# A change to a kernel

A Trainium2 kernel in raw Bass. Each change is traced through the code before it is run; then its result is given, and at the end why.

## The inputs

From the reference program:

~~~python
D_MODEL = 2048
BATCH = 1
SEQ = 256
DEPTH = 1
HEAD_DIM = 64
Q_BLOCK = 128
A_GROUPS = ((128, 1), (512, 4), (2048, 16))
A_HEADS_PER_GROUP = 4
A_HEADS = A_HEADS_PER_GROUP * len(A_GROUPS)
B_HEADS = 8
B_KV_HEADS = 2
B_WINDOW = 128
C_HEADS = 12
C_KV_HEADS = 2
CMP_BLOCK = 32
CMP_STRIDE = 16
CMP_HIDDEN = 256
SLC_BLOCK = 64
SLC_TOPK = 16
C_WINDOW = 512
N_BRANCHES = 3
D_FF = 5632
RMS_EPS = 1e-6
NEG_INF = -1e30
A_OUT = A_HEADS_PER_GROUP * HEAD_DIM
B_OUT = B_HEADS * HEAD_DIM
C_OUT = C_HEADS * HEAD_DIM
A_QKV_COLS = 3 * A_HEADS * HEAD_DIM
B_Q_COLS = B_HEADS * HEAD_DIM
B_KV_COLS = 2 * B_KV_HEADS * HEAD_DIM
C_Q_COLS = C_HEADS * HEAD_DIM
C_KV_COLS = 6 * C_KV_HEADS * HEAD_DIM
C_GATE_COLS = 3 * C_HEADS
GATE_COLS = N_BRANCHES * D_MODEL
IN_COLS = A_QKV_COLS + B_Q_COLS + B_KV_COLS + C_Q_COLS + C_KV_COLS + C_GATE_COLS + GATE_COLS
DEPTH_2 = 2
GRID_W = 64
D_MIX = D_MODEL
N_MIXERS = 4
D_GROUP = D_MIX // N_MIXERS
N_NA_HEADS = D_GROUP // HEAD_DIM
def setup_inputs(seed=0):
    out = dict(first_inputs(seed))
    for name, value in second_inputs(seed + 1).items():
        if name != "x":
            out[name + "_2"] = value
    return out
def setup_inputs(seed=0):
    import zlib
    import numpy as np
    out = dict(_drawn_inputs(seed))
    spreads = {}
    factors = {'qk_gain': 3.149,
     'sinks': 8.0,
     'cmp_pos': 8.0,
     'ffn2_norm': 2.83,
     'norm_g_2': 8.0,
     'b_ada_2': 7.006,
     'na_rel_bias_2': 8.0,
     'conv_b_2': 8.0,
     'conv_ln_g_2': 8.0,
     'conv_ln_b_2': 8.0,
     'final_g_2': 5.523}
    for name, (base, spread) in spreads.items():
        noise = np.random.default_rng([zlib.crc32(name.encode()), seed]).standard_normal(out[name].shape)
        drawn = base * np.exp(spread * noise) if base else spread * noise
        out[name] = __import__('jax').numpy.asarray(drawn.astype(out[name].dtype))
    for name, factor in factors.items():
        out[name] = (out[name] * factor).astype(out[name].dtype)
    return out
~~~

## The kernel

This version passes the check below. Parts that the changes do not touch are left out, as marked.

~~~python
from contextlib import ExitStack
from math import prod
import numpy as np
import concourse.bass as bass
from concourse import mybir
F32 = mybir.dt.float32
F32R = mybir.dt.float32r
ALU = mybir.AluOpType
ACT = mybir.ActivationFunctionType
AXX = mybir.AxisListType.X
P = 128
S = 256
TT = S // P
D = 2048
DC = D // P
FF = 5632
FC = FF // P
DH = 64
EPS = 1e-6
W2 = 2 * P
KC = 4
SLAB = KC * W2
RING = 4
SPLIT_FFN, SPLIT_MIX = 4, 3
WN, WK = 512, 2
DOWN = FC // WK
PARTS = ((0, 6), (6, 11))
ACT_CHUNKS = 4 * max(j1 - j0 for j0, j1 in PARTS)
NCMP, CMP_STRIDE, CMP_END = 15, 16, 31
TAPS = 31
SHIFT = 16
SQUARE = 32
GU_GROUPS, DOWN_GROUPS = FF // WN, D // WN
GU_SLABS = 16 * GU_GROUPS
FFN_SLABS, FFN_GROUPS = GU_SLABS + DOWN * DOWN_GROUPS, GU_GROUPS + len(PARTS) * DOWN_GROUPS
PART_DOWN = [2 * (j1 - j0) for j0, j1 in PARTS]
def part_of(j):
    return next(p for p, (j0, j1) in enumerate(PARTS) if j0 <= j < j1)
def gu_at(j):
    return 16 * j + DOWN_GROUPS * sum(PART_DOWN[:part_of(j)])
# ... lines 41 to 46 left out
PROJ, GATES, BRANCH, OUTG = 18, 24, 24, D // WN
BR_SLABS = 4 + 8 + 16
MIX_SLABS = 4 * PROJ + 1 + 8 + 4 * GATES + BR_SLABS + 8 * OUTG
# ... lines 50 to 52 left out
S_F1, S_MIX = 0, FFN_SLABS
S_F2 = S_MIX + MIX_SLABS
# ... lines 55 to 64 left out
    for first, runs in ((G_F1, ffn), (G_MIX, [-MIX_GROUPS]), (G_F2, ffn), (G_LAY[0], [-LAY_GROUPS]), (G_LAY[1], [-LAY_GROUPS])):
        start = 1 - pairs[-1] if pairs else 0
        for n in runs:
            pairs += [1 - start] * n if n > 0 else [(start + i) % 2 for i in range(-n)]
    return pairs
# ... lines 70 to 83 stand in the diff
    return S_MIX + 4 * p + 2 * min(max(p - CMP_P0, 0), CMP_STEPS)
S_CG = proj_at(PROJ)
S_GATES = S_CG + 1
CGW = DH
NORMED = {1: (0, 2, 0), 2: (2, 2, 0), 3: (4, 2, 0), 4: (6, 2, 1), 5: (8, 2, 1), 6: (10, 2, 1),
# ... lines 89 to 137 left out
    half = DH // 2
# ... lines 139 to 170 left out
AT = 2 * SLAB
SILU = AT + 2 * FC * S
ACTS = ACT_CHUNKS * S
ADA_RING = SILU + 2 * WN
ADA_ACC = ADA_RING + 2 * SLAB
# ... lines 176 to 203 left out
ODD = LT2 + 768
LATE_AT = SILU
UN = max(DIST + MIX_END - BASE_END, ADA_ACC + 2 * WN)
LNX = LPT
# ... lines 208 to 214 stand in the diff
assert RES + TT * D <= LSQ
assert LATE_AT + CONST_COLS - MIX_END <= UN
RAW_GROUPS = 2
XW = S + 2
# ... lines 219 to 223 left out
assert RAW + 2 * DC * XW <= UPAD and RAW + (2 * DC - 4) * XW <= DIAG
# ... lines 225 to 227 left out
    def mark(self, *key):
        key = key[0] if len(key) == 1 else key
        self.n += 1
        self.marks[key] = self.n
        return self.handle, 1
    def after(self, *key):
        key = key[0] if len(key) == 1 else key
        return self.handle, self.marks[key] if self.final else 1
def build(nc, a, out, const, marks, final):
    ctx = ExitStack()
    with ctx:
# ... lines 239 to 242 left out
        def sem(name):
            return ctx.enter_context(nc.semaphore(name))
        def signal(name):
            return Signal(sem(name), marks.setdefault(name, {}), final)
        x = sb("x_res", [P, TT, D])
        hx_at = nc.sbuf_base
        hx = sbr("h_split", [P, 2, DC, S])
        kcs = sb("kcs", [P, 3, NCMP])
        stage = sb("stage", [P, RING, SLAB])
# ... lines 252 to 259 left out
        rstd = sb("rstd", [P, 6, TT])
# ... lines 261 to 273 left out
        arena = sb("arena", [P, arena_pad + SHIFT + 3 * 2 * SLAB + UN])
        arena_at = nc.sbuf_base - (SHIFT + 3 * 2 * SLAB + UN) * 4
        h_plain = nc.alloc_sbuf_tensor_at("h_plain", [P, 2, DC, S], F32, offset=hx_at)
        def over(name, shape, dtype, at):
            return nc.alloc_sbuf_tensor_at(name, shape, dtype, offset=arena_at + 4 * at)
        ws = over("split_slabs", [P, SPLIT_FFN, 2, SLAB], F32R, 0)
        narrow_ws = over("narrow_split_slabs", [P, SPLIT_MIX, 2, SLAB], F32R, SHIFT)
        u_at = SHIFT + 3 * 2 * SLAB
        U = over("U", [P, UN], F32, u_at)
# ... lines 283 to 288 stand in the diff
        raw_last = over("raw_split_last", [P, XW], F32R, u_at + SILU)
        shift_out = sb("shift_out", [P, 2])
        norm_split = over("norm_split", [P, 2, 2, 2 * S], F32R, u_at + LEB)
        osp = over("heads_split", [P, 12, 2, S], F32R, u_at + OSP)
        msp = over("merged_split", [P, 2, DC, S], F32R, u_at + MSP)
        ps = ctx.enter_context(nc.psum_tensor("ps", [P, 8, 512], F32))
        def u(start, *shape):
            v = U[0:shape[0], start:start + prod(shape[1:])]
            if len(shape) == 3:
                v = v.rearrange("p (a b) -> p a b", a=shape[1])
            if len(shape) == 4:
                v = v.rearrange("p (a b c) -> p a b c", a=shape[1], b=shape[2])
            return v
        def cst(name, rows=P):
            lo, hi = CONST[name]
            if hi <= BASE_END:
                return base[0:rows, lo:hi]
            at = DIST + lo - BASE_END if hi <= MIX_END else LATE_AT + lo - MIX_END
            return U[0:rows, at:at + hi - lo]
# ... lines 308 to 314 stand in the diff
        yrs = u(YRS, P, S)
        merged = u(GT, P, 48, S)
        qk, vn = u(QK, P, 25, S), u(VN, P, TT, 9, P)
        oT = u(OT, P, 4, S)
        probs_at = [u(EB, P, EW[0]), u(EB + EW[0], P, EW[1])]
# ... lines 320 to 338 left out
        ident_in, const_in, gain_in, par_in, mix_in, late_in, small_in, final_in, out_done = (sem(n) for n in (
            "ident_in", "const_in", "gain_in", "par_in", "mix_in", "late_in", "small_in", "final_in", "out_done"))
        bias_sp, bias_pool, partner_in = sem("bias_sp"), sem("bias_pool"), sem("partner_in")
        gate_row_in, gate_in = sem("gate_row_in"), sem("gate_in")
        gate_row = nc.dram_tensor("gate_row", (2, D), F32, kind="Internal").ap()
        x_in = [sem(f"x_in{b}") for b in range(4)]
        x_first = sem("x_first")
        slab_in = [sem(f"slab_in{k}") for k in range(RING)]
        ada_in = [sem(f"ada_in{k}") for k in range(2)]
        slab_done = sem("slab_done")
        evacuated = sem("evacuated")
        silu_done = sem("silu_done")
# ... lines 351 to 356 stand in the diff
        joined = signal("raw_parts_joined")
        token_half, x_half, gained = (signal(n) for n in ("token_half", "x_half", "h_gained"))
        h_ready, turned, squared, mean_done, root_done, rstd_ready, scaled, rounded = (signal(n) for n in (
            "h_ready", "x_turned", "squared", "mean_done", "root_done", "rstd_ready", "scaled", "rounded"))
# ... lines 361 to 365 left out
        vec_out = signal("vector_results")
# ... lines 367 to 372 left out
        plain = set()
# ... lines 374 to 405 left out
        def stream():
# ... lines 407 to 437 left out
            for l in range(2):
# ... lines 439 to 446 left out
                for p, q0, q1 in OUT_ORDER:
                    wide_slabs(a["w_out_2"][l], p * WN, q0, q1)
        stream()
        assert len(slabs) == S_END
        loaded, _count = [], [0] * RING
        for n, parts in enumerate(slabs):
            _count[n % RING] += 16 * len(parts)
            loaded.append(_count[n % RING])
        out_slabs = {n for l in range(2) for n in range(S_LAY[l] + LAY_SLABS - 8 * OUTG, S_LAY[l] + LAY_SLABS)}
        in_wide_ring = lambda n: n < S_MIX or S_F2 <= n < S_LAY[0] or n in out_slabs
        stage_starts = (S_F1, S_F2 - 8 * OUTG, S_F2, S_LAY[0] + LAY_SLABS - 8 * OUTG, S_END - 8 * OUTG)
# ... lines 458 to 463 stand in the diff
        by_vector |= {S_LAY[l] + LAY_SLABS - 8 * OUTG + k for l in range(2) for k in (0, 1, 3)}
        nth, nth_pool, nth_vec, slot, before, _user, _k = {}, {}, {}, {}, {}, {}, 0
        last_branch = S_F2 - 8 * OUTG - 1
        for n in range(len(slabs)):
            if n in (S_F1, S_MIX, S_F2, S_LAY[0], min(out_slabs), S_LAY[1] + LAY_SLABS - 8 * OUTG):
# ... lines 469 to 471 left out
            if n in plain:
                continue
            ring_n = SPLIT_FFN if n < S_MIX or S_F2 <= n < S_LAY[0] else SPLIT_MIX
# ... lines 475 to 481 left out
            before[n] = _user.get(slot[n])
            if n >= S_MIX and _k < _new + ring_n:
                before[n] = max(_old.get(slot[n], 0), _old.get(slot[n] + _side, 0))
            if n == S_F2 + 3:
                before[n] = max(before[n], last_branch)
            _user[slot[n]] = _last = n
            _k += 1
        def slab_loaded(n):
            return slab_in[n % RING], loaded[n]
# ... lines 491 to 497 stand in the diff
            return sum(prod(dst.shape[1:]) * dst.shape[0] for dst, _ in slabs[n]) // P
        def acc(g):
            return ps[:, 2 * PAIR[g], :]
        def acc2(g):
            return ps[:, 2 * PAIR[g]:2 * PAIR[g] + 2, :]
        def gate_acc(f):
            return 1 - PAIR[(G_F1, G_F2)[f]]
# ... lines 505 to 614 left out
        def _(sp):
# ... lines 616 to 673 left out
            for l in range(2):
                for n in range(S_LAY[l], S_LAY[l] + LAY_SLABS):
                    load(n)
                    k = n - S_LAY[l] - 6
                    if k == 0:
                        sp.wait_ge(*(h_ready.after("cat", 0, 2) if l else rstd_ready.after(3)))
# ... lines 680 to 689 left out
                    if l == 1 and n == S_LAY[l] + 4 * PIECE + 16:
                        sp.wait_ge(*h_ready.after("cat", 1, 2))
# ... lines 692 to 698 left out
            for k in (2, 3, 4):
                store(k, vec_out.after("res", k))
            sp.wait_ge(out_done, 16 * len(FINAL_PARTS))
        @block.gpsimd
# ... lines 703 to 709 stand in the diff
                m0, m1 = 4 * b, 4 * b + 4
                if (l, b) == (0, 3):
                    m1 = DC - 1
                    nc.gpsimd.tensor_tensor(plain_h[:, m1, :], raw_part(l, 0, m1)[:, 0:S].bitcast(F32), raw_part(l, 1, m1)[:, 0:S].bitcast(F32), ALU.add
                                            ).then_inc(*joined.mark(l, "last"))
                lo_at = raw_views[l][2]
                parts = [raw_views[l][0][:, at + m0 * XW:at + m1 * XW].rearrange("p (c w) -> p c w", c=m1 - m0)[:, :, 0:S].bitcast(F32) for at in (0, lo_at)]
                nc.gpsimd.tensor_tensor(plain_h[:, m0:m1, :], parts[0], parts[1], ALU.add).then_inc(*joined.mark(l, b))
            for n in range(S_END):
                for l in range(2):
                    if n == S_LAY[l] + 2:
                        pool.wait_ge(slab_done, S_LAY[l])
# ... lines 722 to 724 left out
                if n == S_MIX + 8:
                    pool.wait_ge(slab_done, S_MIX)
# ... lines 727 to 730 left out
                if n == S_LAY[0] + MASKED:
                    pool.wait_ge(slab_done, S_LAY[0])
# ... lines 733 to 737 left out
                for l in range(2):
                    if n == S_LAY[l] + MASKED:
                        pool.wait_ge(*gained.after(3 + l, 3, 1))
                        if l == 1:
                            pool.wait_ge(*h_ready.after("cat", 0, 2))
# ... lines 743 to 748 left out
                        for k in range(4):
                            nc.gpsimd.tensor_tensor(nbias[:, 2 * k:2 * k + 2], bias_windows(k), mask, ALU.add).then_inc(*pool_out.mark(l, k))
        @block.tensor
        def _(pe):
# ... lines 753 to 760 left out
            def split_passes(bank, n, moving, first, last, chunks=KC, width=W2, col0=0, outs=2):
# ... lines 762 to 770 left out
                for c in range(outs):
                    for kk in range(chunks):
                        at = col0 + c * P
                        ins = mm(bank[:, c * S:(c + 1) * S], w[1][:, kk, at:at + P], moving(kk, 0),
                                 start=False, stop=last and c == outs - 1 and kk == chunks - 1)
                return ins
            def value_passes(bank, n, k):
# ... lines 778 to 785 left out
                for T in range(TT):
                    for kk in range(KC):
                        ins = mm(bank[:, T * W2:(T + 1) * W2], hx[:, 0, KC * k + kk, T * P:(T + 1) * P], w[1][:, kk, :],
# ... lines 789 to 808 left out
            def head_gates(g, n):
# ... lines 810 to 816 left out
                for kk in range(DC):
                    ins = mm(acc(g)[0:CGW, 0:S], w[1][:, kk, :], hx[:, 0, kk, :], start=False, stop=kk == DC - 1)
# ... lines 819 to 851 left out
            def first_product(g, n, r):
                def passes(k, which, i, first=False, last=False):
                    w = slab_part(n + k, which).rearrange("p (c w) -> p c w", c=KC)
                    for c in range(2):
                        for kk in range(KC):
                            ins = mm(acc(g)[:, c * S:(c + 1) * S], w[:, kk, c * P:(c + 1) * P], hx[:, i, KC * k + kk, :],
                                     start=first and c == 0 and kk == 0, stop=last and c == 1 and kk == KC - 1)
                    return ins
                def high(k):
                    pe.wait_ge(hi_done, nth[n + k])
                    pe.wait_ge(*rounded.after(r, k, 1))
                    passes(k, 0, 0, first=k == 0)
                    pe.wait_ge(*slab_split(n + k))
                    passes(k, 1, 0)
                def low(k):
                    pe.wait_ge(*h_ready.after(r, k))
                    passes(k, 0, 1, last=k == 3).then_inc(slab_done, 1)
# ... lines 869 to 874 left out
            def wide_passes(pair, n, stationary, first, last):
                w = [slab_part(n, i).rearrange("p (c w) -> p c w", c=WK) for i in range(2)]
                pe.wait_ge(hi_done, nth[n])
                for kk in range(WK):
                    for T in range(TT):
                        for i in range(2):
                            mm(ps[:, 2 * pair + T, :], stationary(kk, i)[:, T * P:(T + 1) * P], w[0][:, kk, :],
                               start=first and kk == 0 and i == 0, stop=False)
                pe.wait_ge(*slab_split(n))
                for kk in range(WK):
                    for T in range(TT):
# ... lines 886 to 891 stand in the diff
                    for kk in range(WK):
                        for T in range(TT):
                            ins = mm(ps[:, 2 * pair + T, :], hx[:, k, kk, T * P:(T + 1) * P], w[i][:, kk, :],
                                     start=first and kk == 0, stop=False)
                    return ins
                pe.wait_ge(hi_done, nth[n])
# ... lines 898 to 900 left out
                pe.wait_ge(*h_ready.after(0, 0, "first"))
                sweep(0, 1)
                pe.wait_ge(*slab_split(n))
                sweep(1, 0).then_inc(slab_done, 1)
            def last_passes(pair, n, stationary, r):
                w = [slab_part(n, i).rearrange("p (c w) -> p c w", c=WK) for i in range(2)]
                pe.wait_ge(hi_done, nth[n])
                for T in range(TT):
# ... lines 909 to 911 left out
                    if T == 0:
                        pe.wait_ge(*slab_split(n))
                    for kk in range(WK):
                        ins = mm(ps[:, 2 * pair + T, :], stationary(kk, 0)[:, T * P:(T + 1) * P], w[1][:, kk, :],
                                 start=False, stop=kk == WK - 1)
                    ins.then_inc(*(token_half.mark(r) if T == 0 else (slab_done, 1)))
            def tail_passes(pair, n, stationary, r):
                for T in range(TT):
                    for k in range(TAIL):
                        w = [slab_part(n + k, i).rearrange("p (c w) -> p c w", c=WK) for i in range(2)]
                        if T == 0:
                            pe.wait_ge(hi_done, nth[n + k])
# ... lines 924 to 926 left out
                        if T == 0:
                            pe.wait_ge(*slab_split(n + k))
                        for kk in range(WK):
                            ins = mm(ps[:, 2 * pair + T, :], stationary(k, kk, 0)[:, T * P:(T + 1) * P], w[1][:, kk, :],
                                     start=False, stop=k == TAIL - 1 and kk == WK - 1)
                        if T == 1:
                            ins.then_inc(slab_done, 1)
                        elif k == TAIL - 1:
                            ins.then_inc(*token_half.mark(r))
            def turn_x(r, b):
                if r > 0 and b > 0:
                    pe.wait_ge(*h_ready.after(r, b - 1))
                if r == 0 and b > 1:
                    pe.wait_ge(*h_ready.after(r, b - 2))
# ... lines 941 to 951 left out
            def ada_fold(f):
                pe.wait_ge(const_in, 16)
                pe.wait_ge(ada_summed, ADA_GROUPS * (f + 1))
                mm(ps[:, 4, 0:16 * ADA_GROUPS], fold, ada_sums, start=True, stop=True).then_inc(ada_folded, 1)
            def ffn(f, s0, g0, r):
                def between(i):
                    if i == ADA_AT[-1] + ADA_FOLD:
                        ada_fold(f)
                def gate_and_up(j):
                    for side in range(2):
                        g = g0 + up_group(j)
                        if side == 0 and j not in (PARTS[0][0], PARTS[1][0]):
                            pe.wait_ge(silu_done, GU_GROUPS * f + j)
                        elif g > 0:
                            pe.wait_ge(evacuated, g if side else g - 1)
                        for q in range(8):
                            n = s0 + gu_at(j) + 8 * side + q
                            if (f, j, side, q) == (0, 0, 0, 0):
                                opening_passes(gate_acc(f), n)
# ... lines 971 to 976 stand in the diff
                            if (f, j, side, q) == (0, 0, 1, 5):
                                turn_late_params()
                            if (f, j, side, q) == (1, 0, 0, 1):
                                turn_x(2, 3)
                            between(n - s0)
                def down(part):
                    s1, g1, per, last_j = s0 + down_at(part), g0 + down_group(part), PART_DOWN[part], GU_GROUPS * f + PARTS[part][1]
                    for d in range(DOWN_GROUPS):
                        if d == 0:
                            pe.wait_ge(silu_done, last_j)
# ... lines 987 to 1240 left out
            for l in range(2):
# ... lines 1242 to 1322 left out
                for p, q0, q1 in OUT_ORDER:
                    if q0 == 0:
                        pe.wait_ge(evacuated, g + p - 1)
                    for q in range(q0, q1):
                        if p == 0 and q in (0, 4, 6):
                            pe.wait_ge(*h_ready.after("cat", l, {0: 0, 4: 1, 6: 2}[q]))
# ... lines 1329 to 1342 left out
        def _(act):
            fn = nc.scalar.activation
            def chained(ins, *key):
                ins.then_inc(*act_out.mark(*key))
                act.wait_ge(*act_out.after(*key))
            act.dma_start(base[:, 0:P], const[:, 0:P]).then_inc(ident_in, 16)
            for b in range(4):
                cols = slice(b * WN, (b + 1) * WN)
# ... lines 1351 to 1354 left out
            nc.scalar.preload_act_table_set("silu_and_others")
            cursor = [0]
            def rounded_part(n):
                return fn(slab_part(n, 0, size(n)), stage[:, n % RING, 0:size(n)], ACT.Copy)
# ... lines 1359 to 1365 stand in the diff
                        rounded_part(m).then_inc(hi_done, 1)
                    cursor[0] += 1
            square_n = [0]
            def squares(r, b, tokens=range(TT)):
                if b == 3 and 0 in tokens:
                    nc.scalar.preload_act_table_set("sqrt_and_others")
                for T in tokens:
                    if r > 0 and b == 3 and T == 0:
                        act.wait_ge(*x_half.after(r))
                    elif r > 0:
# ... lines 1376 to 1382 left out
            def rstd_of(r):
                act.wait_ge(*mean_done.after(r))
                fn(root[:, r % 2, :], meansq[:, r % 2, :], ACT.Sqrt, bias=eps, scale=1.0 / D).then_inc(*root_done.mark(r))
# ... lines 1386 to 1399 left out
            def shift_h(r, b, shift):
                act.wait_ge(*scaled.after(r, b))
                act.wait_ge(slab_done, S_LAY[r - 3] + 4 * RAW_GROUPS - 4 + b + 1)
                for c in range(4):
                    m = 4 * b + c
                    last = fn(hx[:, 0, m, :], plain_h[:, m, :], ACT.Identity, bias=shift[:, m:m + 1])
                    if c % 2:
                        last.then_inc(*gained.mark(r, b, c // 2))
            def silu(f, j, s0, r):
                act.wait_ge(slab_done, s0 + gu_at(j) + 8)
                act.wait_ge(*rstd_ready.after(r))
                if f + j > 0:
                    act.wait_ge(act_turned, GU_GROUPS * f + j)
# ... lines 1413 to 1418 stand in the diff
                for k in range(2):
                    fn(ats[:, 0, (at + 2 * k) * S:(at + 2 * k + 2) * S], ps[:, 6 + k, :], ACT.Copy).then_inc(act_hi, 1)
            def late_params():
                act.wait_ge(small_in, SMALL)
                fn(lgt[:, 0, :], logit[:, :, :].rearrange("p a b -> p (a b)"), ACT.Abs).then_inc(*act_out.mark("labs"))
                act.wait_ge(*act_out.after("labs"))
                fn(lgt[:, 1, :], lgt[:, 0, :], ACT.Exp, scale=-1.0).then_inc(*act_out.mark("lexp"))
                act.wait_ge(*vec_out.after("par", 2))
                fn(cact[:, :], pcol("c_2", 0, DC), ACT.Silu).then_inc(*act_out.mark("cact"))
            def ffn_act(f, s0, g0, r):
                def gate_and_up(j):
                    for q in range(16):
                        round_upto(s0 + gu_at(j) + q)
# ... lines 1432 to 1436 left out
                            squares(2, 3)
                        if (f, j, q) == (1, 0, 7):
                            rstd_of(2)
                        if (f, j, q) == (0, 0, 8):
# ... lines 1441 to 1448 stand in the diff
                    per, last = PART_DOWN[part], part == len(PARTS) - 1
                    for i in range(per * DOWN_GROUPS):
                        round_upto(s0 + down_at(part) + i)
                        if i == 8:
                            round_act(f, PARTS[part][1] - 1)
# ... lines 1454 to 1691 left out
        def _(dve):
            v = nc.vector
            def chained(ins, *key):
                ins.then_inc(*vec_out.mark(*key))
                dve.wait_ge(*vec_out.after(*key))
# ... lines 1697 to 1702 left out
                chained(v.tensor_scalar(half, meansq[:, r % 2, :], -0.5 / D, -0.5 * EPS, ALU.mult, ALU.add), "half", r)
# ... lines 1704 to 1708 left out
            def finish(T):
# ... lines 1710 to 1713 left out
                chained(v.tensor_scalar(half, mean_T, -0.5 / D, -0.5 * EPS, ALU.mult, ALU.add), "half", 5, T)
# ... lines 1715 to 1719 left out
                for k, (t, lo, hi) in enumerate(FINAL_PARTS):
                    if t == T and k not in (1, 5):
                        part = u(RES, P, TT, D)[:, T, lo:hi]
# ... lines 1723 to 1733 left out
            def turn_block(r, b, a, ks=range(P // SQUARE)):
                tokens, cols = slice(a * SQUARE, (a + 1) * SQUARE), slice(b * WN, (b + 1) * WN)
# ... lines 1736 to 1739 left out
                for k in ks:
                    part = slice(k * SQUARE, (k + 1) * SQUARE)
# ... lines 1742 to 1764 left out
            def scale_h(l, b):
# ... lines 1766 to 1768 left out
                part, spread = plain_h[:, 4 * b:4 * b + 4, :], ps[:, 5, 0:S].unsqueeze(1).broadcast_to([P, 4, S])
                v.tensor_tensor(part, part, spread, ALU.mult).then_inc(*scaled.mark(3 + l, b))
            def rest_shifted(l, b):
# ... lines 1772 to 1776 left out
                last.then_inc(*h_ready.mark(3 + l, b))
            def norm_mix():
# ... lines 1779 to 1784 left out
                v.tensor_scalar(half_rstd[:, :], rstd[:, 1, :], 0.5, None, ALU.mult).then_inc(*vec_out.mark("half_rstd"))
# ... lines 1786 to 1807 left out
            def slab_lo(n):
                if n in by_vector:
                    dve.wait_ge(hi_done, nth[n])
                    v.tensor_tensor(slab_part(n, 1), stage[:, n % RING, :], slab_part(n, 0).bitcast(F32), ALU.subtract).then_inc(lo_vec, 1)
            def ada(f, m):
                b, k = m // 8, m % 8
# ... lines 1814 to 1820 stand in the diff
                    dve.wait_ge(ada_load, ADA_LOADS * f + m)
                    ins = v.scalar_tensor_tensor(total, w[:, 0, :], cact[:, 2 * k:2 * k + 1], total, ALU.mult, ALU.add)
                ins.then_inc(ada_step, 1)
                dve.wait_ge(ada_step, ADA_LOADS * f + m + 1)
                sums = ada_total if k == 7 else total
                v.scalar_tensor_tensor(sums, w[:, 1, :], cact[:, 2 * k + 1:2 * k + 2], total, ALU.mult, ALU.add).then_inc(ada_load, 1)
                if k == 7:
                    dve.wait_ge(ada_load, ADA_LOADS * f + m + 1)
                    v.transpose(total, ada_total).then_inc(ada_turned, 1)
                    dve.wait_ge(ada_turned, ADA_GROUPS * f + b + 1)
                    v.reduce_sum(ada_sums[:, 16 * b:16 * b + 16], total.rearrange("p (i r) -> p i r", r=SQUARE), AXX).then_inc(ada_summed, 1)
# ... lines 1832 to 1838 left out
            def ffn_vec(f, s0, g0, r):
                def gated(j):
                    at = GU_GROUPS * f + j
                    dve.wait_ge(slab_done, s0 + gu_at(j) + 16)
                    dve.wait_ge(silu_done, at + 1)
# ... lines 1844 to 1847 left out
                def turn_act(j, a):
                    rows = slice(a * SQUARE, (a + 1) * SQUARE)
                    src = u(SILU, P, TT, WN).rearrange("p t (c w) -> p t c w", c=4)
                    dst = ps[:, 6:8, :].rearrange("p k (c t s) -> p t (k c) s", c=2, t=TT)
                    if a == 0:
                        dve.wait_ge(evacuated, g0 + up_group(j) + 1)
                    for b in range(P // SQUARE):
                        turned_rows = slice(b * SQUARE, (b + 1) * SQUARE)
                        last = v.transpose(dst[turned_rows, :, :, rows], src[rows, :, :, turned_rows])
                    if a == P // SQUARE - 1:
                        last.then_inc(act_turned, 1)
                def rest_act(j):
                    at, first = GU_GROUPS * f + j, 4 * (j - PARTS[part_of(j)][0])
                    for k in range(2):
                        part = slice((first + 2 * k) * S, (first + 2 * k + 2) * S)
# ... lines 1863 to 1869 stand in the diff
                        if ADA_AT[m] == i:
                            ada(f, m)
                def residual(p, d):
                    xs, sums, done = x[:, :, d * WN:(d + 1) * WN], acc2(g0 + down_group(p) + d), s0 + down_at(p) + PART_DOWN[p] * (d + 1)
                    if (p, d) != (len(PARTS) - 1, DOWN_GROUPS - 1):
                        dve.wait_ge(slab_done, done)
                        v.scalar_tensor_tensor(xs, sums, 0.5, xs, ALU.mult, ALU.add).then_inc(evacuated, 1)
                    else:
                        dve.wait_ge(*token_half.after(r + 1))
                        v.scalar_tensor_tensor(xs[:, 0], sums[:, 0], 0.5, xs[:, 0], ALU.mult, ALU.add).then_inc(*x_half.mark(r + 1))
                        dve.wait_ge(slab_done, done)
                        v.scalar_tensor_tensor(xs[:, 1], sums[:, 1], 0.5, xs[:, 1], ALU.mult, ALU.add).then_inc(evacuated, 1)
                def gate_and_up(j):
                    follows = j not in (PARTS[0][0], PARTS[1][0])
                    for q in range(16):
                        if follows and q == 3:
                            gated(j - 1)
# ... lines 1887 to 1896 stand in the diff
                            rstd_of(r)
                        if (f, j, q) == (0, 0, 13):
                            late_params()
                        if (f, j, q) == (0, 1, 1):
# ... lines 1901 to 1903 left out
                def down(part):
                    j, per, last = PARTS[part][1] - 1, PART_DOWN[part], part == len(PARTS) - 1
# ... lines 1906 to 1930 left out
            def modulation(f):
                dve.wait_ge(ada_folded, f + 1)
                folded = ps[:, 4, 0:16 * ADA_GROUPS].rearrange("p (c a) -> p c a", a=P // SQUARE)
                for a in range(P // SQUARE):
                    part = slice(a * SQUARE, (a + 1) * SQUARE)
# ... lines 1936 to 1972 left out
            for p in range(PROJ + 1):
                if p < PROJ:
# ... lines 1975 to 1983 left out
                    if p in NORMED:
                        c0, n, _ = NORMED[p]
                        done = v.tensor_tensor(qk[:, c0:c0 + n, :], bank[:, 0:n * S].rearrange("p (c s) -> p c s", c=n), by_token(n), ALU.mult)
                    if p == CMP_GROUP:
                        done = v.tensor_tensor(u(CRAW, P, 2, S), bank.rearrange("p (c s) -> p c s", c=2), by_token(2), ALU.mult)
# ... lines 1989 to 2026 left out
            def of_heads(un, col, *shape):
                E, n = un["E"], prod(shape)
                both = E[:, 0:2 * un["width"]].rearrange("p (g w) -> p g w", g=2)[:, :, col:col + n]
# ... lines 2030 to 2050 left out
            def scale_rows(un):
                E, T = un["E"], un["T"]
# ... lines 2053 to 2140 left out
            for p in range(OUTG + 1):
# ... lines 2142 to 2144 left out
                if p > 0:
                    X, sums = x[:, :, (p - 1) * WN:p * WN], acc2(g + p - 1)
# ... lines 2147 to 2170 left out
            for l in range(2):
# ... lines 2172 to 2176 left out
                def raw_evacuate(q):
# ... lines 2178 to 2180 left out
                    parts = [upad[:, 2 * q + c, TAPS // 2:TAPS // 2 + S] for c in range(2)]
                    for c in range(2):
                        v.tensor_scalar(shift_out[:, c:c + 1], raw_out(l, q, c)[:, S:S + 1], 0.5, None, ALU.mult)
                        ins = v.tensor_tensor(parts[c], raw_out(l, q, c)[:, 0:S], rstd_b[:, :], ALU.mult)
                    ins.then_inc(evacuated, 1)
                    dve.wait_ge(evacuated, g0 + q + 1)
                    for c in range(2):
                        ins = v.tensor_scalar(parts[c], parts[c], 0.5, shift_out[:, c:c + 1], ALU.mult, ALU.add)
# ... lines 2189 to 2201 left out
                def taps(first_tap, last_tap):
                    for at in range(first_tap, min(last_tap, 4 * TAPS)):
# ... lines 2204 to 2206 left out
                        if k == 0:
                            ins = v.tensor_scalar(cy[:, c, :], src, col, pcol("conv_b_2", 4 * l + c), ALU.mult, ALU.add)
                        else:
                            dve.wait_ge(*vec_out.after("tap", l, c, k - 1))
                            ins = v.scalar_tensor_tensor(cy[:, c, :], src, col, cy[:, c, :], ALU.mult, ALU.add)
# ... lines 2212 to 2220 left out
                def evacuate(q):
# ... lines 2222 to 2224 left out
                    if q in (2, 3):
# ... lines 2226 to 2229 left out
                        ins = v.scalar_tensor_tensor(mid, u(LT2, P, 2, S), 1.0, mid, ALU.add, ALU.mult)
                    elif q in (4, 5):
                        ins = v.tensor_scalar(lq[:, c2:c2 + 2, :], k2, DH ** -0.5, None, ALU.mult)
                    elif q in (6, 7):
                        ins = v.tensor_copy(lq[:, 4 + c2:6 + c2, :], k2)
                    elif q in (8, 9, 14, 15):
                        which = 0 if q < 10 else TT
                        ins = v.tensor_copy(lv[:, which:which + TT, c2:c2 + 2, :], bank.rearrange("p (t c d) -> p t c d", t=TT, c=2))
                    elif q in (10, 11):
                        ins = v.tensor_scalar(lq[:, 8 + c2:10 + c2, :], k2, DH ** -0.5, None, ALU.mult)
                    elif q in (12, 13):
                        ins = v.tensor_copy(lq[:, 12 + c2:14 + c2, :], k2)
                    elif q in (16, 17):
                        ins = v.tensor_copy(fx[:, c2:c2 + 2, :], k2)
                    else:
                        dve.wait_ge(*act_out.after("lexp", l, q))
                        ins = v.scalar_tensor_tensor(lgate[:, 2 * (q - 18):2 * (q - 18) + 2, :], u(LT2, P, 2, S), 1.0, k2, ALU.add, ALU.mult)
# ... lines 2247 to 2278 left out
                def rotate(q):
                    c = 8 + 2 * (q - 10)
                    pair = lq[:, c:c + 2, :]
# ... lines 2282 to 2404 left out
                def residual(p):
# ... lines 2406 to 2408 left out
                    parts = (slice(0, 1), slice(1, 2)) if p == OUTG - 1 else (slice(0, TT),)
                    halves = p == OUTG - 1
                    for T in parts:
                        dve.wait_ge(*(token_half.after(4 + l) if halves and T.start == 0 else (slab_done, n + OUT_DONE[p])))
                        sums = acc2(g + p)[:, T, :]
# ... lines 2414 to 2461 left out
~~~

## The check

Each version is built for the chip and then run in the instruction-level simulator with its race detector on. The run must end, and the outputs must be finite and agree with the reference within bounds. A version can fail by a data race, a semaphore race, a deadlock, NaN or inf, wrong values, a read of memory that it has not written, or a refusal by the build. The simulator fills memory that was never written with NaN and refuses most reads of bytes that still belong to an earlier tile.

## Change 1, to the kernel above

~~~diff
--- before.py
+++ after.py
@@ -70,14 +70,13 @@
 PAIR = bank_pairs()
 ADA_GROUPS, ADA_LOADS = 12, 96
 ADA_FOLD = 4
-ADA_EARLY = 64
+ADA_SLABS = (2, 9, 11, 13, 14, 15)
 def ada_places():
-    free = [gu_at(j) + q for j in range(1, GU_GROUPS) for q in range(16) if q not in range(3, 9) and (j, q) >= (1, 9)]
-    early = [free[m * len(free) // ADA_EARLY] for m in range(ADA_EARLY)]
+    early = [gu_at(j) + q for j in range(1, GU_GROUPS) for q in ADA_SLABS]
     free = [down_at(p) + i for p in range(len(PARTS)) for i in range(10, DOWN_GROUPS * PART_DOWN[p] - (8 if p else 0))]
-    late = ADA_LOADS - ADA_EARLY
-    return sorted(early + [free[m * len(free) // late] for m in range(late)])
-ADA_AT = ada_places()
+    late = ADA_LOADS - len(early)
+    return early + [free[m * len(free) // late] for m in range(late)]
+ADA_AT = sorted(ada_places())
 PCOLS = (15, *range(15), 16, 17)
 CMP_P0, CMP_STEPS = 3, 4
 def proj_at(p):
@@ -208,7 +207,14 @@
 YRS = LPT + 512
 TAIL = 3
 FINAL_PARTS = ((0, 0, 1024), (0, 1024, 2048), (1, 0, 512), (1, 512, 1024), (1, 1024, 1536), (1, 1536, 2048))
-LGT = AT - SHIFT + 2 * ACTS
+STR_COLS = WN // 2
+STR_SLABS = (1, 3, 5, 7)
+COMB = AT - SHIFT + 2 * ACTS
+JOIN = COMB + 2 * 4 * len(STR_SLABS) * P
+PLAIN_RING = JOIN + len(STR_SLABS) * WK * S
+ADA_RUN = PLAIN_RING + 2 * 2 * 3 * STR_COLS
+LGT = ADA_RUN + WN
+assert LGT + 96 <= SILU
 MSP = GT + 16 * S
 GATE_B, FINAL_B, DIAG, RES = 0, 8192, CT, CY
 assert YRS + S <= LATE_AT and FINAL_B + D <= CT and DIAG + 2 * WN <= UPAD
@@ -283,6 +289,9 @@
         ats = over("act_split", [P, 2, ACTS], F32R, u_at + AT - SHIFT)
         blocks_r = sbr("blocks_split", [P, P])
         squares_split = over("squares_split", [P, 2, 2, 2 * S], F32R, u_at + SQ_SPLIT)
+        sums_plain = over("slab_sums", [P, SPLIT_FFN, 2, SLAB], F32, 0)
+        comb = over("combined_split", [P, 2, 4, len(STR_SLABS) * P], F32R, u_at + COMB)
+        pws = over("plain_split", [P, 2, 2, 3 * STR_COLS], F32R, u_at + PLAIN_RING)
         raw_views = [(nc.alloc_sbuf_tensor_at("raw_split_0", [P, DC * S + DC * XW], F32R, offset=hx_at),
                       nc.alloc_sbuf_tensor_at("raw_plain_0", [P, DC * S + DC * XW], F32, offset=hx_at), DC * S),
                      (over("raw_split_1", [P, 2 * DC * XW], F32R, u_at + RAW), over("raw_plain_1", [P, 2 * DC * XW], F32, u_at + RAW), DC * XW)]
@@ -308,7 +317,7 @@
         def pcol(name, j=0, n=1):
             return par[:, PCOL[name] + j:PCOL[name] + j + n]
         ident, ones, blocks, fold, eps = cst("ident"), cst("ones"), cst("blocks"), cst("fold"), cst("eps")
-        ada_total, ada_sums = u(ADA_ACC, P, WN), u(ADA_ACC + WN, P, 16 * ADA_GROUPS)
+        ada_run, ada_total, ada_sums = u(ADA_RUN, P, WN), u(ADA_ACC, P, WN), u(ADA_ACC + WN, P, 16 * ADA_GROUPS)
         lnx = u(LNX, P, S)
         lgt, w2 = u(LGT, P, 3, 32), u(W2C, P, 2, 2, DH)
         plain_h = u(CY, P, DC, S)
@@ -351,6 +360,8 @@
         hi_done, lo_pool, lo_vec = sem("hi_done"), sem("lo_pool"), sem("lo_vec")
         act_hi, act_lo = sem("act_hi"), sem("act_lo")
         act_turned = sem("act_turned")
+        slab_summed, plain_hi, plain_lo = sem("slab_summed"), sem("plain_hi"), sem("plain_lo")
+        gate_copied, gate_summed, comb_hi, comb_ready = sem("gate_copied"), sem("gate_summed"), sem("comb_hi"), sem("comb_ready")
         ada_step, ada_load = sem("ada_step"), sem("ada_load")
         ada_turned, ada_summed, ada_folded = sem("ada_turned"), sem("ada_summed"), sem("ada_folded")
         block_turned = signal("block_turned")
@@ -458,6 +469,10 @@
         by_vector = {n for n in wide if (n + (n > S_CG)) % 2 and n - max(s for s in stage_starts if s <= n) >= 4}
         by_vector |= {n for l in range(2) for n in range(S_LAY[l], S_LAY[l] + 4 * PIECE) if n - S_LAY[l] not in RAW_BY_POOL}
         by_vector |= {S_F2 + 1, S_F2 + 3}
+        by_vector -= {s + gu_at(j) + q for s in (S_F1, S_F2) for j in range(1, GU_GROUPS) for q in range(16)}
+        by_vector |= {s + gu_at(j) + q for s in (S_F1, S_F2) for j in range(1, GU_GROUPS) for q in (10, 15)}
+        summed = [s + gu_at(j) + q for s in (S_F1, S_F2) for j in range(1, GU_GROUPS) for q in STR_SLABS]
+        nth_sum = {n: k + 1 for k, n in enumerate(summed)}
         by_vector -= {s + gu_at(j) + 5 for s in (S_F1, S_F2) for j in range(1, GU_GROUPS) if j != PARTS[1][0]}
         by_vector -= {s + down_at(p) + 5 for s in (S_F1, S_F2) for p in range(len(PARTS))}
         by_vector |= {proj_at(p) + 2 for p in range(1, PROJ)} | {S_GATES + 4 * p + 2 for p in range(GATES)}
@@ -491,7 +506,15 @@
         def slab_split(n):
             return (lo_vec, nth_vec[n]) if n in by_vector else (lo_pool, nth_pool[n])
         def released(n):
+            if n in nth_sum:
+                return plain_lo, nth_sum[n]
             return (slab_done, n + 1) if n in plain else slab_split(n)
+        def plain_part(n, which):
+            return pws[:, nth_sum[n] % 2, which, :]
+        def sums_of(n):
+            return sums_plain[:, slot[n], 1, :]
+        def col_blocks(v):
+            return v.rearrange("p (b w) -> p b w", w=STR_COLS)
         def slab_part(n, which, width=SLAB):
             return (ws if in_wide_ring(n) else narrow_ws)[:, slot[n], which, 0:width]
         def size(n):
@@ -703,7 +726,8 @@
         def _(pool):
             def rest(n):
                 pool.wait_ge(hi_done, nth[n])
-                nc.gpsimd.tensor_tensor(slab_part(n, 1, size(n)), stage[:, n % RING, 0:size(n)],
+                whole = sums_of(n) if n in nth_sum else stage[:, n % RING, 0:size(n)]
+                nc.gpsimd.tensor_tensor(slab_part(n, 1, size(n)), whole,
                                         slab_part(n, 0, size(n)).bitcast(F32), ALU.subtract).then_inc(lo_pool, 1)
             def join_raw(l, b):
                 pool.wait_ge(*h_ready.after("raw", l, b))
@@ -886,6 +910,33 @@
                         ins = mm(ps[:, 2 * pair + T, :], stationary(kk, 0)[:, T * P:(T + 1) * P], w[1][:, kk, :],
                                  start=False, stop=last and kk == WK - 1)
                 ins.then_inc(slab_done, 1)
+            def summed_passes(pair, n, q, first, last):
+                m = STR_SLABS.index(q)
+                whole = [col_blocks(plain_part(n, i)) for i in range(2)]
+                sums = [col_blocks(slab_part(n, i)) for i in range(2)]
+                def tokens(kk, T):
+                    return lambda i: hx[:, i, WK * q + kk, T * P:(T + 1) * P]
+                def combined(s):
+                    return lambda i: comb[:, i, s, m * P:(m + 1) * P]
+                low, high = slice(0, STR_COLS), slice(STR_COLS, WN)
+                of_plain = ((tokens(0, 0), ps[:, 4, low]), (combined(3), ps[:, 2 * pair, low]), (tokens(1, 0), ps[:, 2 * pair, high]))
+                of_sums = ((combined(0), ps[:, 5, low]), (combined(1), ps[:, 5, high]), (combined(2), ps[:, 4, high]),
+                           (tokens(1, 1), ps[:, 2 * pair + 1, high]))
+                pe.wait_ge(plain_hi, nth_sum[n])
+                for k, (stationary, sums_to) in enumerate(of_plain):
+                    for i in range(2):
+                        mm(sums_to, stationary(i), whole[0][:, k, :], start=first and k == 0 and i == 0, stop=False)
+                pe.wait_ge(hi_done, nth[n])
+                for k, (stationary, sums_to) in enumerate(of_sums):
+                    for i in range(2):
+                        mm(sums_to, stationary(i), sums[0][:, k, :], start=first and k == 0 and i == 0, stop=False)
+                pe.wait_ge(plain_lo, nth_sum[n])
+                for k, (stationary, sums_to) in enumerate(of_plain):
+                    mm(sums_to, stationary(0), whole[1][:, k, :], start=False, stop=last and k == 2)
+                pe.wait_ge(*slab_split(n))
+                for k, (stationary, sums_to) in enumerate(of_sums):
+                    ins = mm(sums_to, stationary(0), sums[1][:, k, :], start=False, stop=last and k > 0)
+                ins.then_inc(slab_done, 1)
             def opening_passes(pair, n):
                 w = [slab_part(n, i).rearrange("p (c w) -> p c w", c=WK) for i in range(2)]
                 def sweep(i, k, first=False):
@@ -971,6 +1022,12 @@
                                 continue
                             if j == 0 and side == 0 and (q % 2 == 0 or (f, q) == (0, 1)):
                                 pe.wait_ge(*h_ready.after(r, q // 2))
+                            if n in nth_sum:
+                                if (j, q) == (1, STR_SLABS[0]):
+                                    pe.wait_ge(comb_ready, f + 1)
+                                summed_passes(gate_acc(f), n, q, q == STR_SLABS[0], q == 7)
+                                between(n - s0)
+                                continue
                             wide_passes(PAIR[g0] if side else gate_acc(f), n, lambda kk, i, q=q: hx[:, i, WK * q + kk, :], q == 0, q == 7)
                             if (f, j, side) == (0, 0, 0) and q in (1, 2):
                                 turn_first(1 + q)
@@ -1359,7 +1416,15 @@
             def round_upto(n):
                 while cursor[0] <= min(n, len(slabs) - 1):
                     m = cursor[0]
-                    if m not in plain:
+                    if m in nth_sum:
+                        k = nth_sum[m]
+                        act.wait_ge(*slab_loaded(m))
+                        if k > 2:
+                            act.wait_ge(slab_done, summed[k - 3] + 1)
+                        fn(plain_part(m, 0), stage[:, m % RING, STR_COLS:SLAB], ACT.Copy).then_inc(plain_hi, 1)
+                        act.wait_ge(slab_summed, k)
+                        fn(slab_part(m, 0), sums_of(m), ACT.Copy).then_inc(hi_done, 1)
+                    elif m not in plain:
                         act.wait_ge(*slab_loaded(m))
                         if before[m] is not None:
                             act.wait_ge(slab_done, before[m] + 1)
@@ -1413,6 +1478,20 @@
                 for T in range(TT):
                     last = fn(u(SILU, P, TT, WN)[:, T, :], ps[:, 2 * gate_acc(f) + T, :], ACT.Silu, scale=rstd[:, r, T:T + 1])
                 last.then_inc(silu_done, 1)
+            def copy_gate(f, j, s0):
+                act.wait_ge(slab_done, s0 + gu_at(j) + 8)
+                act.wait_ge(act_turned, GU_GROUPS * f + j)
+                fn(u(SILU + STR_COLS, P, STR_COLS), ps[:, 4, 0:STR_COLS], ACT.Copy).then_inc(gate_copied, 1)
+            def silu_summed(f, j, r):
+                act.wait_ge(gate_summed, (GU_GROUPS - 1) * f + j)
+                for T in range(TT):
+                    half = u(SILU, P, TT, WN)[:, T, :]
+                    last = fn(half, half, ACT.Silu, scale=rstd[:, r, T:T + 1])
+                last.then_inc(silu_done, 1)
+            def round_combined(f):
+                act.wait_ge(*vec_out.after("combined", f))
+                fn(comb[:, 0, :, :].rearrange("p s m -> p (s m)"), u(COMB + 4 * len(STR_SLABS) * P, P, 4 * len(STR_SLABS) * P), ACT.Copy
+                   ).then_inc(comb_hi, 1)
             def round_act(f, j):
                 act.wait_ge(act_turned, GU_GROUPS * f + j + 1)
                 at = 4 * (j - PARTS[part_of(j)][0])
@@ -1441,8 +1520,14 @@
                             act.wait_ge(const_in, 16)
                             fn(blocks_r[:, :], blocks, ACT.Copy).then_inc(*act_out.mark("blocks"))
                             rstd_of(0)
-                        if q == 11:
+                        if j == 0 and q == 11:
                             silu(f, j, s0, r)
+                        if j == 0 and q == 12:
+                            round_combined(f)
+                        if j > 0 and q == 11:
+                            copy_gate(f, j, s0)
+                        if j > 0 and q == 14:
+                            silu_summed(f, j, r)
                         if (f, j, q) == (0, 0, 15):
                             late_params()
                 def down(part):
@@ -1814,7 +1899,7 @@
                 dve.wait_ge(ada_in[m % 2], 16 * ((ADA_LOADS * f + m) // 2 + 1))
                 if k == 0 and ADA_GROUPS * f + b >= 1:
                     dve.wait_ge(ada_summed, ADA_GROUPS * f + b)
-                w, total = u(ADA_RING, P, 2, WK, WN)[:, m % 2], ps[:, 5, :]
+                w, total = u(ADA_RING, P, 2, WK, WN)[:, m % 2], ada_run
                 if k == 0:
                     ins = v.tensor_scalar(total, w[:, 0, :], cact[:, 0:1], None, ALU.mult)
                 else:
@@ -1863,7 +1948,44 @@
                         dve.wait_ge(act_hi, 2 * at + k + 1)
                         last = v.tensor_tensor(ats[:, 1, part], ps[:, 6 + k, :], ats[:, 0, part].bitcast(F32), ALU.subtract)
                     last.then_inc(act_lo, 1)
+                def sum_slab(n):
+                    dve.wait_ge(*slab_loaded(n))
+                    dve.wait_ge(slab_done, before[n] + 1)
+                    whole, sums = col_blocks(stage[:, n % RING, :]), col_blocks(sums_of(n))
+                    chained(v.tensor_tensor(sums[:, 0:2, :], whole[:, 0:1, :].broadcast_to([P, 2, STR_COLS]), whole[:, 1:3, :], ALU.subtract), "sum1", n)
+                    chained(v.tensor_tensor(sums[:, 2, :], whole[:, 2, :], sums[:, 0, :], ALU.subtract), "sum2", n)
+                    v.tensor_tensor(sums[:, 3, :], whole[:, 3, :], sums[:, 2, :], ALU.subtract).then_inc(slab_summed, 1)
+                    dve.wait_ge(plain_hi, nth_sum[n])
+                    v.tensor_tensor(plain_part(n, 1), stage[:, n % RING, STR_COLS:SLAB], plain_part(n, 0).bitcast(F32), ALU.subtract
+                                    ).then_inc(plain_lo, 1)
+                def combine():
+                    n = len(STR_SLABS)
+                    dve.wait_ge(*h_ready.after(r, 3))
+                    both = u(JOIN, P, n, WK * S)
+                    parts = [h_plain[:, i, :, :].rearrange("p (m c) s -> p m (c s)", m=n)[:, :, WK * S:2 * WK * S] for i in range(2)]
+                    chained(v.tensor_tensor(both, parts[0], parts[1], ALU.add), "joined", f)
+                    a11, a21, a12, a22 = (both[:, :, k * P:(k + 1) * P] for k in range(4))
+                    s1, s3, s2, s4 = (u(COMB + (4 + s) * n * P, P, n, P) for s in range(4))
+                    v.tensor_tensor(s3, a21, a11, ALU.subtract)
+                    chained(v.tensor_tensor(s1, a21, a22, ALU.add), "comb1", f)
+                    chained(v.tensor_tensor(s2, s1, a11, ALU.subtract), "comb2", f)
+                    v.tensor_tensor(s4, a12, s2, ALU.subtract).then_inc(*vec_out.mark("combined", f))
+                def rest_combined():
+                    n = 4 * len(STR_SLABS) * P
+                    dve.wait_ge(comb_hi, f + 1)
+                    v.tensor_tensor(comb[:, 1, :, :].rearrange("p s m -> p (s m)"), u(COMB + n, P, n),
+                                    comb[:, 0, :, :].rearrange("p s m -> p (s m)").bitcast(F32), ALU.subtract).then_inc(comb_ready, 1)
+                def sum_gate(j):
+                    dve.wait_ge(gate_copied, (GU_GROUPS - 1) * f + j)
+                    part, pair = u(SILU, P, 4, STR_COLS), 2 * gate_acc(f)
+                    fifth = col_blocks(ps[:, 5, :])
+                    chained(v.tensor_tensor(part[:, 2, :], part[:, 1, :], ps[:, 4, STR_COLS:WN], ALU.add), "gate2", f, j)
+                    chained(v.tensor_tensor(part[:, 0:4:3, :], part[:, 2:3, :].broadcast_to([P, 2, STR_COLS]), fifth, ALU.add), "gate3", f, j)
+                    chained(v.tensor_tensor(part[:, 2, :], part[:, 3, :], fifth[:, 0, :], ALU.add), "gate4", f, j)
+                    v.tensor_tensor(u(SILU, P, TT, WN), u(SILU, P, TT, WN), ps[:, pair:pair + 2, :], ALU.add).then_inc(gate_summed, 1)
                 def between(i):
+                    if s0 + i in nth_sum:
+                        sum_slab(s0 + i)
                     if f == 0 or i not in (1, 3):
                         slab_lo(s0 + i)
                     for m in range(ADA_LOADS):
@@ -1887,10 +2009,16 @@
                         if (j, q) == (PARTS[1][0], 3):
                             residual(0, DOWN_GROUPS - 1)
                         between(gu_at(j) + q)
-                        if follows and 4 <= q < 8:
-                            turn_act(j - 1, q - 4)
+                        if follows and 5 <= q < 9:
+                            turn_act(j - 1, q - 5)
                         if follows and q == 11:
                             rest_act(j - 1)
+                        if j > 0 and q == 12:
+                            sum_gate(j)
+                        if j == 0 and q == 11:
+                            combine()
+                        if j == 0 and q == 12:
+                            rest_combined()
                         if (j, q) == (0, 7):
                             mean(r)
                         if (j, q) == (0, 9):
~~~

### Trace

1. The hunks, in order.
- ADA_AT: six fixed slabs per group j≥1, the rest in the down phase.
- Layout: COMB, JOIN, PLAIN_RING, ADA_RUN; LGT moves up; a new assert.
- Views `sums_plain`, `comb`, `pws`.
- `ada_run` replaces PSUM bank 5 as the ada total.
- Seven semaphores.
- `by_vector` for j≥1 becomes q 10 and 15; `summed` and `nth_sum` for q 1, 3, 5, 7.
- `released`, `plain_part`, `sums_of`, `col_blocks`.
- Pool `rest` reads `sums_of` for summed slabs.
- PE `summed_passes` uses banks 4, 5 and the gate pair, behind `comb_ready`.
- ACT: summed rounding, `copy_gate`, `silu_summed`, `round_combined`.
- DVE: `sum_slab`, `combine`, `rest_combined`, `sum_gate`; `turn_act` one slab later.

2. ADA_AT. Early count 10·6 = 60, late 36. Down free places: range(10,48) is 38, range(10,32) is 22, together 60, so m·60//36 is distinct. The last is 35·60//36 = 58, the same place as 31·60//32 = 58 before, so the fold stays put. The list is sorted. Places 13, 14, 15 now put load m two slabs after load m−2, where the old spacing 97/64 gave about three. The issuing code of the ada DMAs is left out; whether its lookahead tolerates this stays open.

3. Layout. Relative to AT: COMB = 12272, JOIN = +4096 = 16368, PLAIN_RING = +2048 = 18416, ADA_RUN = +3072 = 21488, LGT = 22000, end 22096. SILU is AT+2·44·256 = AT+22528, so the assert holds. `ats` ends exactly at COMB. `ws` is 8192 words, ending at U index 2032 = AT−SHIFT, so it does not reach `ats`. `over(..., u_at + COMB)` and `u(COMB + 2048, ...)` agree on the second half of `comb`. Offsets of SQ_SPLIT, DIST and others are left out, so other tenants of this gap cannot be checked fully. Squares precede `mean(r)` on DVE at q=7, ahead of `combine` at q=11.

4. Is the algebra right? Stage blocks: B11 (0), B12 (1), B21 (2), B22 (3). `sum_slab` gives t0=B11−B12, t1=B11−B21, t2=B21−t0, t3=B22−t2. The plain part from column 256 holds B12, B21, B22. `combine` gives s1=A21+A22 (index 0), s3=A21−A11 (1), s2=s1−A11 (2), s4=A12−s2 (3). With columns swapped this is the Winograd form: bank 4 low A11·B12 = P1, bank 4 high s2·t2 = P6, bank 5 low s1·t0 = P5, bank 5 high s3·t1 = P7. The pair gets s4·B21 in T0 low, A12·B22 in T0 high and A22·t3 in T1 high.
`sum_gate`: block 1 = P1 (copied), block 2 = P1+P6, blocks 0 and 3 = that + P5 and + P7, block 2 = block 3 + P5. Needed: T0 low U2+P5, T0 high P1, T1 high U2+P7, T1 low U2+P7+P5. T1 high needs +A22·t3: t3 = B22−t2, that is −T4, so the sign agrees. All four match. `0:4:3` picks blocks 0 and 3.

5. Are the chunks of A the same? `both` takes (c s) 512:1024 of each group of four chunks, so chunks 4m+2 and 4m+3. Slab q=2m+1 uses WK·q = 4m+2. Order inside is A11, A21, A12, A22 as unpacked. Agreed. `combine` waits on `h_ready.after(r, 3)`, the wait PE uses before its last hx chunks.

6. Written bits. At q=1 the bank 4 start comes with P1 low; bank 4 high follows without start onto cleared bits and overwrites, as the Trainium skill states for a bank-wide `first_mm`. Bank 5 likewise: low starts, high overwrites. Neither half had accumulated before that start. The gate pair was started at q=0 by `wide_passes`, whose first pass covers 512 columns in each bank; summed passes add. Slabs 3, 5, 7 use no start. The low regions get no stop, but neither does the c=0 half in `split_passes`.

7. Bank 4 and 5 reuse. PE of j+1 waits `silu_done, 11f+j+1`, which follows `gate_summed` and so both `copy_gate` and `sum_gate`. For j=6, `down` waits `silu_done` of its last_j. ACT reads bank 4 first; DVE waits `gate_copied`, so the two never meet there. `sum_gate` gives DVE one PSUM input each time. Can late parameter transposes of j=0 still be running at (1,1)? `plain_hi` at (1,1) follows ACT `late_params`, which waits `vec_out.after("par", 2)`. `ada_fold` writes bank 4 after `ada_summed`, behind every `sum_gate` in DVE order.

8. SBUF rings. Slot 1 of `ws` receives sums after `slab_done, before[n] + 1`; ACT rounds after `slab_summed`; Pool subtracts in place after `hi_done`, on identical addresses. No summed slab is in `by_vector` (only 10 and 15), so `slab_lo` never touches them. `pws`: k=3 waits `summed[0]+1`, the former user of that parity. Stage release is `plain_lo`, after `plain_hi` and the DVE reads. Chained waits cover t0 to t2 and s1 to s2, as the Trainium skill warns that DVE gives no read-after-write safety by itself; t3 is read only behind `slab_summed`, and s4 behind the "combined" mark.

9. SILU. `copy_gate` writes after `act_turned, 11f+j`, so `turn_act(j-1)` has finished. `gate_summed` counts 10 per f: f=1, j=1 waits 11, the eleventh increment. `silu_done` stays one per j. `rstd_ready` was waited by ACT in `silu` at j=0.

10. Deadlock. ACT (j,1) needs DVE `sum_slab` (j,1), before `gated(j-1)` at q=3. DVE (j−1,12) needs ACT q=11, which needs slabs ≤7 of j−1. ACT q=14 needs DVE q=12; DVE q=15 needs ACT q=15. No cycle. At j=0, ACT q=12 needs DVE `combine` at q=11, and DVE q=12 needs that rounding. PE (1,1) needs `comb_ready`, from (0,12). At (6,1) `sum_slab` waits for a slab of the last down group, before `residual(0,3)` at q=3, which that group does not need.
`turn_act` now ends at q=8. ACT's `round_act` place in this loop is left out: were it at q≤6, ACT would wait for DVE q=8 while DVE at q=7 waits `plain_hi` from ACT q=7. At q=7 or later, after `round_upto`, it works. `rest_act` at q=11 implies only an upper limit.

11. `ada_run` in SBUF: w and total both start at partition 0, so no quadrant mismatch. `v.transpose(total, ada_total)` is SBUF to SBUF in 32×32 blocks. The k=0 overwrite waits `ada_summed`.

12. Weighing. No printed line yields a fault. The riskiest new access is PE's first write to banks 4 and 5 in each group, closed by `silu_done` behind `gate_summed`. Open are the hidden ada load lookahead, the hidden `round_act` place and unseen tenants of the gap. The likeliest failure would be a hang; the forecast is a pass.

Verdict before the run: it passes the check (chance of passing: 71 in 100).

### Result

The version read memory that it had not written, or went out of bounds.

~~~text
RuntimeError: Attempt to read data for sbuf tensor h_plain_49 (id: 31) accessed memory that's potentially conflicting with
  - h_split (line 248, 
~~~

## Trying a fix

The message, cut after "line 248,", refuses a read through `h_plain` of bytes that belong to `h_split`, the tensor `hx`. Both start at `hx_at` with one shape and differ in dtype. PE takes its products from `hx`, so before `h_ready.after(r, 3)` releases `combine` both halves have to be held under `hx`. `combine`, new in the change, then builds `parts` from `h_plain[:, i, :, :]`. Addresses and the wait are right, but the name is not the one that owns the bytes. The repair has to read them as plain floats through their owner, as `join_raw` does with `raw_views[l][0]` and `.bitcast(F32)`. Writing h through `h_plain` instead would move the refusal to PE. The other new overlays hold: `sums_plain` is written before ACT and Pool read it, Pool rewrites its bytes through `ws`, and `comb` and `pws` are read under the names last written.

~~~diff
--- before.py
+++ after.py
@@ -1963,5 +1963,5 @@
                     dve.wait_ge(*h_ready.after(r, 3))
                     both = u(JOIN, P, n, WK * S)
-                    parts = [h_plain[:, i, :, :].rearrange("p (m c) s -> p m (c s)", m=n)[:, :, WK * S:2 * WK * S] for i in range(2)]
+                    parts = [hx[:, i, :, :].rearrange("p (m c) s -> p m (c s)", m=n)[:, :, WK * S:2 * WK * S].bitcast(F32) for i in range(2)]
                     chained(v.tensor_tensor(both, parts[0], parts[1], ALU.add), "joined", f)
                     a11, a21, a12, a22 = (both[:, :, k * P:(k + 1) * P] for k in range(4))
~~~

The read now goes through `hx`, the name under which PE reads the same halves, and `.bitcast(F32)` keeps element size, steps and count, so the sum in `JOIN` is the intended one. No wait, count or space changes. The remaining risk is a second fault behind the first: the new code after `combine` has not run yet, and the place of `round_act`, the ada loads and other users of the gap below `SILU` are left out. A pass is likely. Chance of passing: 72 in 100.

The patched version passed the check.

The run confirms that reading through `hx` satisfies the check; the patched version was not run on a chip. The patch only quiets the check: addresses, values, element size and waits stay as they were, so it gives up no overlap and no part of the change. No other printed read goes through `h_plain`. The lines that write the h that `combine` reads are left out; that they write it through `hx` is inferred from the message and from the pass. That writing through `h_plain` "would move the refusal to PE" was not tried.

## Why change 1 failed

The rule comes from the check's statement: the simulator refuses most reads of bytes that still belong to another tensor, here a read through an alias. `h_plain` is already declared in the passing kernel, but `combine` brings its only printed read; what protected any other use there is not printed.

On a chip (not run) this fault would do no harm: the Trainium skill's SBUF page describes an operand as a start address with steps and counts, with no tensor name, and `h_ready.after(r, 3)` stands before the read in both versions.

The trace in hindsight. Step 5 stopped too early, though what it states holds. It compared chunk numbers, concluded "Agreed", and closed ordering with "`combine` waits on `h_ready.after(r, 3)`, the wait PE uses before its last hx chunks". That treats `h_plain` and `hx` as one buffer and does not ask under which name the bytes were written. The printed code gave the hint: `offset=hx_at` makes an alias, while PE's operand is `hx[:, i, WK * q + kk, ...]`.

Step 3 compared alias addresses for `ws`, `ats` and `comb`, but left out this pair. Step 12's "No printed line yields a fault" therefore fell, and its guess that a hang was the likeliest failure missed the kind of fault too. The algebra of step 4 and the chunk match of step 5 hold in the patched version.

To carry over. When a change adds a read through a second tensor laid over another's bytes, find which name wrote those bytes last; matching offsets and a correct semaphore wait do not satisfy this checker, while a bitcast of the owning tensor does.
